# A change to a kernel

A Trainium2 kernel in raw Bass. Each change is traced through the code before it is run; then its result is given, and at the end why.

## The inputs

From the reference program:

~~~python
D_MODEL = 2048
BATCH = 1
SEQ = 256
DEPTH = 2
CTX_LEN = 256
GRID_W = 64
EPS = 1e-6
POOL_WINDOWS = (2, 4, 8, 16)
POOL_W = D_MODEL // 2
POOL_GROUP = POOL_W // len(POOL_WINDOWS)
CONV_W = D_MODEL // 2
CONV_K = 3
EVEN_IN = 2 * POOL_W + 4 * CONV_W
HG_DK = 128
HG_HEADS = D_MODEL // HG_DK
HG_DV = D_MODEL // HG_HEADS
HG_K = HG_HEADS * HG_DK
HG_V = HG_HEADS * HG_DV
ODD_IN = 3 * HG_K + 2 * HG_V
CHUNK = 64
N_EVEN = (DEPTH + 1) // 2
N_ODD = DEPTH // 2
ROPE_THETA = 10000.0
ROPE_DIM = 64
Q_BLOCK = 128
NORM_EPS = 1e-6
NEG_INF = -1e30
DA_HEADS = 4
DA_QK_DIM = 64
DA_V_DIM = 128
DA_WIDTH = DA_HEADS * DA_V_DIM
DA_SUBLN_EPS = 1e-5
SW_HEADS = 16
SW_KV_HEADS = 2
SW_HEAD_DIM = 64
SW_WINDOW = 128
SW_WIDTH = SW_HEADS * SW_HEAD_DIM
SW_KV_WIDTH = SW_KV_HEADS * SW_HEAD_DIM
MLA_HEADS = 4
MLA_NOPE_DIM = 128
MLA_ROPE_DIM = 64
MLA_V_DIM = 128
MLA_Q_RANK = 512
MLA_KV_RANK = 512
MLA_WIDTH = MLA_HEADS * MLA_V_DIM
D_MIX = DA_WIDTH + SW_WIDTH + MLA_WIDTH
D_IN = 5952
def setup_inputs(seed=0):
    out = dict(first_inputs(seed))
    for name, value in second_inputs(seed + 1).items():
        if name != "x":
            out[name + "_2"] = value
    return out
def setup_inputs(seed=0):
    import zlib
    import numpy as np
    out = dict(_drawn_inputs(seed))
    spreads = {}
    factors = {'ev_conv_b': 8.0,
     'diff_subln_w_2': 10.553,
     'sink_logits_2': 27.149,
     'mla_q_norm_w_2': 8.0,
     'mla_kv_norm_w_2': 7.73}
    for name, (base, spread) in spreads.items():
        noise = np.random.default_rng([zlib.crc32(name.encode()), seed]).standard_normal(out[name].shape)
        drawn = base * np.exp(spread * noise) if base else spread * noise
        out[name] = __import__('jax').numpy.asarray(drawn.astype(out[name].dtype))
    for name, factor in factors.items():
        out[name] = (out[name] * factor).astype(out[name].dtype)
    return out
~~~

## The kernel

This version passes the check below. Parts that the changes do not touch are left out, as marked.

~~~python
import concourse.bass as bass
from concourse import mybir
from contextlib import ExitStack, contextmanager
import math
import numpy as np
F32 = mybir.dt.float32
F32R = mybir.dt.float32r
I32 = mybir.dt.int32
ACT = mybir.ActivationFunctionType
ALU = mybir.AluOpType
AX = mybir.AxisListType
P = 128
D = 2048
KT = D // P
SEQ = 256
TOK = 2 * SEQ
# ... lines 17 to 30 left out
BLK = 512
# ... lines 32 to 83 left out
class Chain:
    def __init__(self, eng, sem):
        self.eng, self.sem, self.n, self.it, self.stride, self.base = eng, sem, 0, None, 0, 0
# ... lines 87 to 92 left out
    def done(self):
        self.eng.wait_ge(self.sem, self.value())
    @contextmanager
    def loop(self, it, first, count, stride):
        start = self.n
        if isinstance(it, int):
            yield
            return
        self.it, self.stride = it, stride
        self.n = start - first * stride
        base = self.n
        yield
        assert self.n - base == stride, (self.sem, self.n - base)
        self.it = None
        self.n = start + count * stride
# ... lines 108 to 133 left out
    return slice(at, at + n)
def flat_rows(ap):
    names = "abcd"[:len(ap.shape)]
    flat = ap.rearrange(f"{' '.join(names)} -> ({' '.join(names)})") if len(names) > 1 else ap
    return flat.rearrange("(r p) -> r p", p=P)
A_Q, A_K, A_V, A_G, B_Q, B_K, B_G, C_Q, C_KV, C_KR, C_G = 0, 512, 1024, 1536, 2048, 3072, 3328, 4352, 4864, 5376, 5440
BLOCKS = [("cq", 4), ("ckv", 4), ("kvr", 4), ("bq0", 4), ("uq_nope", 1), ("uq_rope", 1), ("ukv_k", 1), ("ukv_v", 1),
          ("bg0", 4), ("bq1", 4), ("bg1", 4), ("aq", 4), ("ak", 4), ("av", 4), ("ag", 4), ("cg", 4)]
COLUMN = {"cq": C_Q, "ckv": C_KV, "bq0": B_Q, "bq1": B_Q + 512, "bg0": B_G, "bg1": B_G + 512, "aq": A_Q, "ak": A_K,
          "av": A_V, "ag": A_G, "cg": C_G}
BNUM = {name: i for i, (name, _) in enumerate(BLOCKS)}
BLOCK_OF = [i for i, (_, n) in enumerate(BLOCKS) for _ in range(n)]
NPROJ = len(BLOCK_OF)
HYB_LOADS = [{"kvr": 4, "uq_nope": 4, "uq_rope": 4, "ukv_k": 4, "ukv_v": 4}.get(BLOCKS[b][0], 1) for b in BLOCK_OF] + [1] * 16
PAIRS = [("m", 0), ("m", 1)] + [("b", i) for i in range(8)] + [("a", i) for i in range(4)]
NPAIR = len(PAIRS)
AFTER = {7: ["move cq"], 11: ["norm cq"], 15: ["move ckv"], 19: ["norm ckv"], 23: ["move kvr"], 25: ["turn kvr"],
         31: ["move bq0"], 33: ["turn bq0", "move uq_nope"], 35: ["move uq_rope"], 37: ["turn uq_rope", "move ukv_k"],
         39: ["move ukv_v"], 59: ["turn bq1"], 75: ["turn aq"], 83: ["turn ak"], 103: ["move cg"]}
for _n in range(NPAIR):
    _at = 41 + 4 * _n + (4 if PAIRS[_n][0] == "a" else 0)
    for _what, _h in (("score", _at), ("flip", _at + 3), ("weigh", _at + 5)):
        AFTER.setdefault(_h, []).append(f"{_what} {_n}")
for _h, _name in ((48, "bg0"), (56, "bq1"), (64, "bg1"), (72, "aq"), (80, "ak"), (88, "av"), (96, "ag")):
    AFTER.setdefault(_h, []).append(f"move {_name}")
USE45 = [x for i in sorted(AFTER) for x in AFTER[i] if x.split()[0] in ("norm", "score", "weigh")]
USE67 = [x for i in sorted(AFTER) for x in AFTER[i] if x.split()[0] in ("turn", "flip")]
TURNS = [x.split()[1] for i in sorted(AFTER) for x in AFTER[i] if x.startswith("turn")]
YT = KT // 2
TWO_PI = 6.283185307179586
PI_HI = 6.28125
PI_MID = float(np.float32(TWO_PI - PI_HI))
# ... lines 166 to 172 stand in the diff
        def sb(name, shape, dt=F32):
            return ctx.enter_context(nc.sbuf_tensor(name, shape, dt))
        def sem(name):
            return ctx.enter_context(nc.semaphore(name))
        raw = sb("raw", [P, RAW, 4 * BLK])
        wh = sb("wh", [P, SPL, 4 * BLK], F32R)
        wl = sb("wl", [P, SPL, 4 * BLK], F32R)
        hTh = sb("hTh", [P, KT, TOK], F32R)
        hTl = sb("hTl", [P, KT, TOK], F32R)
        cst = sb("cst", [P, NCONST])
        prm = sb("prm", [P, 4 * P])
        adaT = sb("adaT", [P, 96, 2])
        s4 = sb("s4", [P, P], F32R)
        dg = sb("dg", [P, 4, P])
        small = sb("small", [P, 512])
        arena = sb("arena", [P, ARENA])
        ps = ctx.enter_context(nc.psum_tensor("ps", [P, 8, BLK], F32))
        x_save = nc.dram_tensor("x_save", (SEQ, D), F32, kind="Internal").ap()
        def C(name, n=None):
            w = dict(CONSTS)[name] if n is None else n
            return cst[:, CCOL[name]:CCOL[name] + w]
        ident, ones = C("ident"), C("ones")
        eps = C("eps")[:, 0:1]
        def area(at, *dims):
            n = int(np.prod(dims))
            v = arena[:, at:at + n]
            if len(dims) == 2:
                v = v.rearrange("p (a b) -> p a b", a=dims[0])
            if len(dims) == 3:
                v = v.rearrange("p (a b c) -> p a b c", a=dims[0], b=dims[1])
            return v
        X4 = area(0, 4, D)
# ... lines 205 to 211 left out
        PO = area(S0 + 6 * FLAT + 2 * TOK, 2, TOK)
        INV = area(S0 + 6 * FLAT + 4 * TOK, TOK)
        PW = area(S0 + 6 * FLAT + 5 * TOK, 2, 256)
        AROW = dg[:, :, :].rearrange("p a b -> p (a b)")
        GE = PO
        CX, CB, CC = area(S0, TOK), area(S0 + TOK, TOK), area(S0 + 2 * TOK, TOK)
        CT = area(S0 + 3 * TOK, 2, SEQ)
        CG, CE = area(S0 + 4 * TOK, TOK), INV
        U = area(S0 + 5 * TOK, 2, SEQ + 2)
# ... lines 221 to 225 left out
        Z, R, B = (area(W1 + 2 * TOK * i, 2, TOK) for i in range(3))
# ... lines 227 to 241 left out
        M = 2 * D
# ... lines 243 to 248 left out
        SR, TM = area(M + 7680, 2, BLK), area(M + 8704, 2, SEQ)
# ... lines 250 to 294 left out
        s_raw = [sem(f"raw_arrived{i}") for i in range(RAW)]
        s_load = sem("load_step")
        s_hi, s_lo, s_used = sem("high_ready"), sem("low_ready"), sem("chunk_used")
        s_dve, s_act = sem("dve_step"), sem("act_step")
        s_cst, s_prow, s_prT, s_prm = sem("const_arrived"), sem("param_rows"), sem("param_turned"), sem("param_ready")
        s_sil, s_s4h, s_s4 = sem("silu_ready"), sem("silu_high"), sem("silu_split")
        s_arow, s_adaP, s_adaT = sem("ada_row"), sem("ada_turned"), sem("ada_ready")
        s_mod = sem("mod_ready")
        s_xin = sem("x_arrived")
        s_rs, s_dg = sem("rstd_ready"), sem("diag_ready")
        s_sqp, s_ssq = sem("squares_taken"), sem("squares_added")
        s_pt, s_ph, s_phi, s_plo = sem("h_turned"), sem("h_ready"), sem("h_high"), sem("h_low")
        s_pg, s_pv = sem("pool_gate_moved"), sem("pool_moved")
        s_inv, s_po, s_mix, s_py = sem("pool_consts"), sem("pooled"), sem("pool_mixed"), sem("pool_out")
        s_ce, s_cx, s_cv = sem("conv_gate_moved"), sem("conv_moved"), sem("conv_out")
        s_yh, s_yl = sem("y_high"), sem("y_low")
        s_gd, s_gb, s_gbe = sem("gate_diag"), sem("gate_spread"), sem("gate_moved")
        s_oe = sem("out_moved")
        s_xr, s_xa, s_save = [sem(f"residual_arrived{i}") for i in range(2)], sem("residual_added"), sem("x_saved")
        s_out = sem("result_stored")
        s_hev = sem("head_moved")
        s_f, s_ln, s_b, s_ex, s_kdr = sem("forget_ready"), sem("log_forget"), sem("decay_summed"), sem("decay_exp"), sem("keys_ready")
        s_vT, s_v, s_kT, s_kd = sem("v_turned"), sem("v_ready"), sem("k_turned"), sem("k_moved")
        s_ds, s_st, s_scp, s_sc = sem("state_steps"), sem("states_ready"), sem("scores"), sem("scores_masked")
        s_o, s_osq, s_sq, s_rso, s_y1 = sem("head_summed"), sem("head_squared"), sem("squares_summed"), sem("head_rstd"), sem("head_out")
        s_sgr = sem("head_gate")
        s_l1 = sem("layer1_region_free")
        s_pos, s_posf, s_posT, s_ang, s_sin = sem("positions"), sem("positions_float"), sem("positions_turned"), sem("angles"), sem("sines")
        s_lp, s_lam, s_lamx = sem("layer_params"), sem("lambda_parts"), sem("lambda_exp")
        s_bm = [sem(f"block_moved{i}") for i in range(2)]
        s_45, s_67 = sem("banks45_read"), sem("banks67_read")
        s_qs, s_qd, s_qn, s_qh, s_qhi, s_qlo = sem("rank_stats"), sem("rank_diag"), sem("rank_turned"), sem("rank_scaled"), sem("rank_high"), sem("rank_low")
# ... lines 327 to 333 stand in the diff
        adaw = a["ada_w"].rearrange("l (c t p) n -> l c p t n", t=4, p=P)
        evw = a["ev_w_in"][0]
        w_out0 = a["ev_w_out"][0].rearrange("(c t p) n -> c p t n", t=4, p=P)
        @block.sync
        def _(sp):
            def load(ch, pieces):
                sp.wait_ge(s_lo, ch.half(1) - 2 * RAW)
                sp.sem_inc(s_load, 1)
                for dst, src in pieces:
                    sp.dma_start(dst, src).then_inc(s_raw[ch.raw], 16)
            def slot4(ch):
                return raw[:, ch.raw, :].rearrange("p (t n) -> p t n", t=4)
            with sp.Fori(0, 8) as b:
                for c in range(4):
                    ch = st.chunk("ada", b, c)
                    load(ch, [(slot4(ch), adaw[0, c][:, :, bass.ds(b * BLK, BLK)])])
            for g in range(4):
                for i in range(12):
                    ch = st.chunk("pool", g, i)
                    if i in POOL_AT:
                        c = POOL_AT.index(i)
                        load(ch, [(raw[:, ch.raw, t * BLK:(t + 1) * BLK].rearrange("p (a n) -> p a n", a=2),
                                   evw[(4 * c + t) * P:(4 * c + t + 1) * P, 0:2 * POOL_W]
                                   .rearrange("p (a n) -> p a n", a=2)[:, :, g * 256:(g + 1) * 256]) for t in range(4)])
                    else:
                        c = POOL_ADA.index(i)
                        b = 8 + 2 * g + c // 4
                        load(ch, [(slot4(ch), adaw[b // 12, c % 4][:, :, (b % 12) * BLK:(b % 12 + 1) * BLK])])
            with sp.Fori(0, 8) as j:
                for c in range(4):
                    ch = st.chunk("conv", j, 2 * c)
                    load(ch, [(raw[:, ch.raw, t * BLK:(t + 1) * BLK].rearrange("p (a n) -> p a n", a=4),
# ... lines 366 to 369 left out
            with sp.Fori(0, 2) as i:
# ... lines 371 to 374 left out
            with sp.Fori(0, HEADS) as h:
# ... lines 376 to 388 left out
            with sp.Fori(0, 2) as L:
# ... lines 390 to 414 left out
        def _(act):
# ... lines 416 to 434 left out
            nc.scalar.activation(sile, prm[:, 0:32], ACT.Exp, scale=-1.0).then_inc(s_sil, 1)
# ... lines 436 to 439 left out
            nc.scalar.activation(lbt, lbt, ACT.Exp).then_inc(s_sil, 1)
            def inverse_rms(n, T):
                act.wait_ge(s_ssq, n)
                step(nc.scalar.activation(rs[:, 0:T], ssq[:, 0:T], ACT.Ln, scale=1.0 / D, bias=eps)).done()
                nc.scalar.activation(rs[:, 0:T], rs[:, 0:T], ACT.Exp, scale=-0.5).then_inc(s_rs, 1)
# ... lines 445 to 450 left out
                    step(nc.scalar.activation(ps[:, 2 * (u % 4):2 * (u % 4) + 2, :], X[:, u // 2, f].rearrange("p (a b) -> p a b", a=2),
                                              ACT.Square, accum_out=part[:, u:u + 1]))
                step.done()
                act.sem_inc(s_sqp, 1)
            def y_squares(T, bank, n, SQ):
                for t in range(T):
                    step(nc.scalar.activation(SQ, ps[:, bank + t, :], ACT.Square, accum_out=part[:, 4 * t + n:4 * t + n + 1])).done()
                    act.sem_inc(s_sqp, 1)
            for c in range(4):
                hi(st.chunk("ada", 0, c))
            act.wait_ge(s_xin, 64)
            for t in range(4):
                step(nc.scalar.activation(ps[:, 0:4, :], X4[:, t, :].rearrange("p (a b) -> p a b", a=4), ACT.Square,
                                          accum_out=ssq[:, t:t + 1])).done()
            act.sem_inc(s_ssq, 1)
            for c in range(4):
                hi(st.chunk("ada", 1, c))
            inverse_rms(1, 4)
            with act.Fori(2, 8) as b:
                for c in range(4):
                    hi(st.chunk("ada", b, c))
            def high_h(r, hb, n, split):
                for k in range(KT):
                    act.wait_ge(s_ph, r * KT + (k + 1))
                    nc.scalar.activation(hTh[:, k, 0:n], hb[:, k % 4, 0:n], ACT.Copy).then_inc(s_phi, 1)
                    split(k)
            hi(st.chunk("pool", 0, 0))
            hi(st.chunk("pool", 0, 1))
            high_h(0, HB, TOK, lambda k: None)
            def pool_move(g):
                if g:
                    act.wait_ge(s_po, g)
# ... lines 483 to 489 stand in the diff
            for g in range(4):
                for i in range(0 if g else 2, 12):
                    ch = st.chunk("pool", g, i)
                    if i == 0:
                        hi(ch, halves=(0,))
                        if g:
                            pool_move(g - 1)
                        hi(ch, halves=(1,))
                        if g:
                            pool_consts(g - 1)
                    else:
                        hi(ch)
            hi(st.chunk("conv", 0, 0), halves=(0,))
            pool_move(3)
            hi(st.chunk("conv", 0, 0), halves=(1,))
            pool_consts(3)
            for i in range(1, 8):
                hi(st.chunk("conv", 0, i))
            def conv_move(j):
                act.wait_ge(s_used, st.chunk("conv", j, 6).half(1))
# ... lines 510 to 516 stand in the diff
                hi(st.chunk("conv", j, 0), halves=(1,))
                for i in range(1, 8):
                    hi(st.chunk("conv", j, i))
            def high_y(k, Yk, n):
                nc.scalar.activation(hTh[:, k, 0:n], Yk, ACT.Copy).then_inc(s_yh, 1)
            hi(st.chunk("out0", 0, 0))
            conv_move(7)
            for k in range(8):
                high_y(k, Y0[:, k, :], TOK)
            hi(st.chunk("out0", 0, 1))
            act.wait_ge(s_cv, 9)
            for k in range(8, KT):
                high_y(k, Y0[:, k, :], TOK)
            def spread(r, q, v, G):
                act.wait_ge(s_gb, r + 1)
                nc.scalar.activation(G[:, v, q * BLK:(q + 1) * BLK], ps[:, 6 + r % 2, :], ACT.Copy).then_inc(s_gbe, 1)
            def load_x(u, src, XR):
                act.dma_start(XR[:, u % 2, :], src(u // 2)[:, (u % 2) * (D // 2):(u % 2 + 1) * (D // 2)]).then_inc(s_xr[u % 2], 16)
            def residual(T, src, XR, base):
                for u in range(2, 2 * T):
                    act.wait_ge(s_xa, base + (u - 1))
                    load_x(u, src, XR)
            def out_split(name, i, before):
                for m in range(before, 16):
                    hi(st.chunk(name, i, m))
            x_of = lambda t: (a["x"][0] if t < 2 else a["ctx"][0])[(t % 2) * P:(t % 2 + 1) * P, :]
            for u in range(2):
                load_x(u, x_of, XR0)
            spreads = {2: (0, 1, 2), 3: (3, 4, 5, 6), 4: (7,)}
            for m in range(2, 16):
                hi(st.chunk("out0", m // 8, m % 8))
                for r in spreads.get(m, ()):
# ... lines 549 to 566 left out
            def head(h, split, comp=True, fin=True):
                split(0)
                if comp:
                    act.wait_ge(s_used, st.chunk("hg", h, 0).half(1) - 2)
                    act.wait_ge(s_kdr, h * 2)
                    for d in range(2):
                        nc.scalar.activation(Z[:, d, :], ps[:, d, :], ACT.Exp, scale=-1.0).then_inc(s_hev, 1)
# ... lines 574 to 577 left out
                    nc.scalar.activation(GH, ps[:, 3, SEQ:TOK], ACT.Exp, scale=-1.0).then_inc(s_hev, 1)
# ... lines 579 to 582 left out
                def decays(d):
# ... lines 584 to 586 left out
                    nc.scalar.activation(R[:, d, :], R[:, d, :], ACT.Exp)
                    nc.scalar.activation(QD[:, d, :], B[:, d, 0:SEQ], ACT.Exp)
                    nc.scalar.activation(KI[:, d, :], B[:, d, 0:SEQ], ACT.Exp, scale=-1.0)
                    nc.scalar.activation(DEC[:, d, :], last, ACT.Exp).then_inc(s_ex, 1)
# ... lines 591 to 612 left out
            def head_rms(h):
                act.wait_ge(s_sq, h)
                step(nc.scalar.activation(RH, pQ, ACT.Ln, scale=1.0 / P, bias=eps)).done()
                nc.scalar.activation(RH, RH, ACT.Exp, scale=-0.5).then_inc(s_rso, 1)
# ... lines 617 to 627 left out
            with act.Fori(2, HEADS) as h, step.loop(h, 2, HEADS - 2, 1):
# ... lines 629 to 658 left out
            def hyb_layer(L):
                count = lambda total, n: L * total + n
                banks = lambda b: ps[:, 2 * (b % 2):2 * (b % 2) + 2, :]
# ... lines 662 to 665 left out
                hyb_split(L, 1)
                high_h(L + 2, HBN, SEQ, lambda k: hyb_split(L, {8: 2, 13: 3}[k]) if k in (8, 13) else None)
                for i, n in enumerate(("q1", "k1", "q2", "k2")):
                    act.dma_start(LQ[:, i, :], a[f"diff_lambda_{n}_2"][bass.ds(L, 1), :].rearrange("o n -> (o n)").partition_broadcast(P)).then_inc(s_lp, 16)
                act.dma_start(SUB, a["diff_subln_w_2"][bass.ds(L, 1), :].rearrange("o n -> (o n)").partition_broadcast(P)).then_inc(s_lp, 16)
                act.dma_start(SNK, a["sink_logits_2"][bass.ds(L, 1), :].rearrange("o n -> (o n)").partition_broadcast(P)).then_inc(s_lp, 16)
                act.wait_ge(s_save, L * 32 + 64)
                def read67(x):
                    return count(len(USE67), USE67.index(x) + 1)
                def done(i):
                    b = BLOCK_OF[i]
                    act.wait_ge(s_used, st.chunk("hyb", L, i).half(1))
                    return b, BLOCKS[b][0]
                def move(name, i):
                    b, _ = done(i)
                    if name in ("cq", "ckv"):
                        v = ("cq", "ckv").index(name)
                        dst = (SR, VC)[v]
                        for t in range(2):
                            step(nc.scalar.activation(dst[:, t, :], banks(b)[:, t, :], ACT.Square, accum_out=qss[:, 2 * v + t:2 * v + t + 1])).done()
                        nc.scalar.activation(dst, banks(b), ACT.Copy).then_inc(s_bm[b % 2], 1)
                        step(nc.scalar.activation(qrs[:, 2 * v:2 * v + 2], qss[:, 2 * v:2 * v + 2], ACT.Ln, scale=1.0 / 512, bias=eps)).done()
                        nc.scalar.activation(qrs[:, 2 * v:2 * v + 2], qrs[:, 2 * v:2 * v + 2], ACT.Exp, scale=-0.5).then_inc(s_qs, 1)
                    elif name in ("uq_nope", "ukv_k"):
                        dst = QN if name == "uq_nope" else KN
                        nc.scalar.activation(dst.rearrange("p (a b) c -> p a b c", a=2), banks(b).rearrange("p a (b c) -> p a b c", b=2),
                                             ACT.Copy).then_inc(s_bm[b % 2], 1)
                    elif name in ("ukv_v", "av"):
                        nc.scalar.activation(VC if name == "ukv_v" else AV, banks(b), ACT.Copy).then_inc(s_bm[b % 2], 1)
                    elif name[1] == "g":
                        if name != "cg":
                            act.wait_ge(s_tn, count(len(TURNS), TURNS.index({"bg0": "uq_rope", "bg1": "bq1", "ag": "ak"}[name]) + 1))
# ... lines 698 to 704 stand in the diff
                        act.wait_ge(s_qh, count(8, 4 * v + k + 1))
                        nc.scalar.activation(hTh[:, 4 * v + k, SEQ:TOK], HQ[:, k, :], ACT.Copy).then_inc(s_qhi, 1)
                def turn_move(name):
                    act.wait_ge(s_tn, count(len(TURNS), TURNS.index(name) + 1))
                    if name == "kvr":
                        nc.scalar.activation(KR, ps[:, 7, 0:SEQ], ACT.Copy)
                        src, dst = ps[:, 6, :].rearrange("p (a b) -> p a b", a=2), BK
                    elif name == "uq_rope":
                        src, dst = ps[:, 6, :].rearrange("p (a b) -> p a b", a=2), QR
                    else:
                        src = ps[:, 6:8, :].rearrange("p x (a b) -> p x a b", a=2)
                        dst = {"bq0": BQ[:, 0:4, :], "bq1": BQ[:, 4:8, :], "aq": AQ, "ak": AK}[name].rearrange("p (x a) b -> p x a b", x=2)
                    nc.scalar.activation(dst, src, ACT.Copy).then_inc(s_67, 1)
                def score(n):
                    act.wait_ge(s_nm, count(NPAIR, n + 1))
                    for q, seg in ((0, slice(0, 2 * P)), (1, slice(2 * P, 3 * P))):
                        for m in range(2):
                            at = 2 * q + m
                            ins = nc.scalar.activation(EX[:, m, seg], EX[:, m, seg], ACT.Exp, bias=NM[:, at:at + 1], accum_out=LS[:, at:at + 1])
                    if PAIRS[n][0] == "b":
                        ins = nc.scalar.activation(ES, ES, ACT.Exp)
                    ins.then_inc(s_e, 1)
                def flip(n):
                    act.wait_ge(s_fl, count(NPAIR, n + 1))
                    if n:
                        act.wait_ge(s_W, count(NPAIR, n))
                    k = 1 if PAIRS[n][0] == "a" else 2
                    nc.scalar.activation(PT[:, 0:k, :], ps[:, 6:6 + k, 0:3 * P], ACT.Copy).then_inc(s_67, 1)
                def weigh(n):
                    kind, h = PAIRS[n]
                    if kind == "a":
                        act.wait_ge(s_W, count(NPAIR, n + 1))
# ... lines 737 to 739 left out
                        step(nc.scalar.activation(ors, oss, ACT.Ln, scale=1.0 / P, bias=C("eps")[:, 1:2])).done()
                        nc.scalar.activation(ors, ors, ACT.Exp, scale=-0.5).then_inc(s_os, 1)
# ... lines 742 to 753 left out
                for i in range(6, 2 * NPROJ):
                    if i + 3 < 2 * NPROJ:
                        hyb_split(L, (i + 3) // 2, ((i + 3) % 2,))
                    if i == 8:
                        act.wait_ge(s_lam, count(1, 1))
                        nc.scalar.activation(lamt[:, 0:2], lamt[:, 0:2], ACT.Exp).then_inc(s_lamx, 1)
# ... lines 760 to 780 left out
            with act.Fori(0, 2) as L, step.loop(L, 0, 2, ACT_STEPS):
                hyb_layer(L)
        @block.tensor
        def _(pe):
# ... lines 785 to 827 left out
            with pe.Fori(1, 8) as b:
# ... lines 829 to 868 left out
            for g in range(4):
                if g:
                    pe.wait_ge(s_pg, g)
# ... lines 872 to 896 left out
            pe.wait_ge(s_pg, 4)
# ... lines 898 to 905 left out
            with pe.Fori(1, 8) as j:
                pe.wait_ge(s_ce, j)
# ... lines 908 to 953 left out
            def head_proj(h, c, banks):
                ch = st.chunk("hg", h, c)
                order = [(t, f) for t in range(2) for f in range(5)] if c or not banks else [(t, f) for f in range(5) for t in range(2)]
                for t, f in order:
# ... lines 958 to 960 left out
                    if f == 0 and not banks:
                        ahead(1, X4, 4, k)
                    w = slice(t * 2 * BLK + f * P, t * 2 * BLK + (f + 1) * P)
                    if k == 0 and banks and f < 4:
# ... lines 965 to 1043 left out
            with pe.Fori(2, HEADS) as h:
# ... lines 1045 to 1075 left out
            def hyb_layer(L):
# ... lines 1077 to 1133 left out
                def norm(name):
# ... lines 1135 to 1137 left out
                    src = (SR, VC)[v]
# ... lines 1139 to 1144 left out
                def turn_block(name):
                    free67("turn " + name)
                    pe.wait_ge(s_rr, count(len(TURNS), TURNS.index(name) + 1))
                    src, n = (KS, 3) if name == "kvr" else (SR, 2 if name == "uq_rope" else 4)
# ... lines 1149 to 1240 left out
            with pe.Fori(0, 2) as L:
                hyb_layer(L)
        @block.vector
        def _(dve):
# ... lines 1245 to 1265 left out
            step(nc.vector.reciprocal(sile, sile)).done()
# ... lines 1267 to 1280 left out
            step(nc.vector.reciprocal(lbs, lbs)).done()
# ... lines 1282 to 1295 left out
            with dve.Fori(1, 8) as b:
# ... lines 1297 to 1326 left out
                            ins = nc.vector.tensor_scalar(hb[:, k % 4, seg], ps[:, 4 + k % 4, seg], A(k, v), B(k, v), ALU.mult, ALU.add)
                    ins.then_inc(s_ph, 1)
                    if k:
                        low(k - 1)
                    split(k)
                low(KT - 1)
            diag(1, 4)
            ada_columns(8)
            dve.wait_ge(s_adaT, 9)
            modulation(0)
            lo(st.chunk("pool", 0, 0))
            lo(st.chunk("pool", 0, 1))
            low_h(0, HB, TOK, lambda k, v: modA[:, k, v:v + 1], lambda k, v: adaT[:, k, v:v + 1], lambda k: None)
            dve.wait_ge(s_plo, KT)
            step(nc.vector.memset(area(S0, 2 * FLAT), 0.0)).done()
            def rows(buf, r, at=0):
                return buf[:, :, r * LATROW + PAD + at:r * LATROW + PAD + at + GRID_W]
            def pool_out(g):
                dve.wait_ge(s_mix, g + 1)
                for o in range(2):
                    ins = nc.vector.scalar_tensor_tensor(out=Y0[:, 2 * g + o, :], in0=ps[:, 6 + o, :],
                                                         scalar=pcol("ev_pool_scale", 2 * g + o), in1=G2[:, o, :],
                                                         op0=ALU.mult, op1=ALU.mult)
                ins.then_inc(s_py, 1)
            def pool_v(g):
                dve.wait_ge(s_used, st.chunk("pool", g, POOL_AT[3]).half(1))
                if g:
                    dve.wait_ge(s_po, g)
                for t in range(2):
                    nc.vector.tensor_copy(V[:, t, 0:4 * LATROW].rearrange("p (r c) -> p r c", r=4)[:, :, PAD:PAD + GRID_W],
                                          ps[:, t, 0:SEQ].rearrange("p (r c) -> p r c", r=4))
                    ins = nc.vector.tensor_copy(V[:, t, 4 * LATROW + PAD:4 * LATROW + PAD + SEQ], ps[:, t, SEQ:TOK])
# ... lines 1359 to 1366 stand in the diff
                step(nc.vector.memset(area(S0 + 2 * FLAT, 2 * FLAT), 0.0)).done()
                step(nc.vector.tensor_copy(SA[:, :, 4 * LATROW:FLAT], V[:, :, 4 * LATROW:FLAT]))
                if w == 2:
                    step(nc.vector.tensor_copy(rows(SA, 0), rows(V, 0)))
                    for r in range(1, 4):
                        step(nc.vector.tensor_tensor(rows(SA, r), rows(V, r), rows(V, r - 1), ALU.add))
                else:
                    step(nc.vector.tensor_tensor(rows(SA, 0), rows(V, 0), rows(V, 1), ALU.add))
                    step(nc.vector.tensor_tensor(rows(SB_, 0), rows(V, 2), rows(V, 3), ALU.add)).done()
                    if w == 4:
                        step(nc.vector.tensor_tensor(rows(SA, 1), rows(SA, 0), rows(V, 2), ALU.add))
                        step(nc.vector.tensor_tensor(rows(SA, 2), rows(SA, 0), rows(SB_, 0), ALU.add))
                        step(nc.vector.tensor_tensor(rows(SA, 3), rows(SB_, 0), rows(V, 1), ALU.add))
                    else:
                        for r in (1, 2, 3):
                            step(nc.vector.tensor_tensor(rows(SA, r), rows(SA, 0), rows(SB_, 0), ALU.add))
                        step(nc.vector.tensor_tensor(rows(SA, 0), rows(SA, 0), rows(SB_, 0), ALU.add))
                step.done()
            def pool_means(g, w):
                src, dst, span, n = S0 + 2 * FLAT, S0 + 4 * FLAT, 1, 2 * FLAT
                while span < w:
                    n -= span
                    step(nc.vector.tensor_tensor(area(dst, n), area(src, n), area(src + span, n), ALU.add)).done()
                    src, dst, span = dst, src, 2 * span
                W = area(src, 2, FLAT)
                dve.wait_ge(s_inv, 32 * (g + 1))
                PL = PO[:, :, 0:SEQ].rearrange("p a (r c) -> p a r c", r=4)
                lat = W[:, :, 0:4 * LATROW].rearrange("p a (r c) -> p a r c", r=4)[:, :, :, PAD - w // 2:PAD - w // 2 + GRID_W]
                latv = V[:, :, 0:4 * LATROW].rearrange("p a (r c) -> p a r c", r=4)[:, :, :, PAD:PAD + GRID_W]
                c0 = 4 * LATROW + PAD
                for t in range(2):
                    step(nc.vector.tensor_tensor(PL[:, t], lat[:, t], INV[:, 0:SEQ].rearrange("p (r c) -> p r c", r=4), ALU.mult))
                    step(nc.vector.tensor_tensor(PO[:, t, SEQ:TOK], W[:, t, c0 - w // 2:c0 - w // 2 + SEQ], INV[:, SEQ:TOK], ALU.mult))
                step.done()
                for t in range(2):
                    step(nc.vector.tensor_tensor(PL[:, t], PL[:, t], latv[:, t], ALU.subtract))
                    ins = nc.vector.tensor_tensor(PO[:, t, SEQ:TOK], PO[:, t, SEQ:TOK], V[:, t, c0:c0 + SEQ], ALU.subtract)
                ins.then_inc(s_po, 1)
            for g in range(4):
                for i in range(0 if g else 2, 12):
                    if i == 0 and g:
                        pool_v(g - 1)
                    lo(st.chunk("pool", g, i))
                    if i == 1 and g:
                        ada_row(8 + 2 * g, st.chunk("pool", g - 1, 11))
                        pool_gate(g - 1)
                        pool_rows(g - 1, POOL_WINDOWS[g - 1])
                    if i == 4 and g:
                        ada_columns(8 + 2 * g)
                        pool_means(g - 1, POOL_WINDOWS[g - 1])
                    if i == 6:
                        ada_row(9 + 2 * g, st.chunk("pool", g, 5))
                    if i == 9:
                        ada_columns(9 + 2 * g)
                    if i == 10 and g:
                        pool_out(g - 1)
            def conv_mix(j):
                dve.wait_ge(s_ce, j + 1)
                dve.wait_ge(s_cx, j + 1)
                w0, w1, w2 = (prm[:, bass.ds(PCOL["ev_conv_w"] + 8 * i + j, 1)] for i in range(3))
# ... lines 1427 to 1435 stand in the diff
                step(nc.vector.tensor_tensor(CT, CT, v3(CB), ALU.mult)).done()
                nc.vector.tensor_tensor(Y0[:, bass.ds(8 + j, 1), :].rearrange("p a b -> p (a b)"), CT.rearrange("p a b -> p (a b)"), CG,
                                        ALU.mult).then_inc(s_cv, 1)
            def conv_x(j):
                dve.wait_ge(s_used, st.chunk("conv", j, 6).half(1))
                dve.wait_ge(s_cv, j + 1)
                nc.vector.tensor_copy(CX, ps[:, 0, :])
                nc.vector.tensor_copy(CB, ps[:, 1, :]).then_inc(s_cx, 1)
            pool_v(3)
            for i in range(8):
                lo(st.chunk("conv", 0, i))
                if i == 1:
                    ada_row(16, st.chunk("pool", 3, 11))
                    pool_gate(3)
                    pool_rows(3, POOL_WINDOWS[3])
                if i == 3:
                    ada_columns(16)
                    pool_means(3, POOL_WINDOWS[3])
                if i == 6:
                    pool_out(3)
# ... lines 1456 to 1462 stand in the diff
                ada_row(j + 16, st.chunk("conv", j - 1, 7))
                conv_mix(j - 1)
                lo(st.chunk("conv", j, 2))
                lo(st.chunk("conv", j, 3))
                ada_columns(j + 16)
                for i in range(4, 8):
                    lo(st.chunk("conv", j, i))
            def low_y(k, Yk, n, base):
                dve.wait_ge(s_yh, base + k + 1)
                nc.vector.tensor_tensor(hTl[:, k, 0:n], Yk, hTh[:, k, 0:n].bitcast(F32), ALU.subtract).then_inc(s_yl, 1)
            def gate_scale(l):
                g = prm[:, PCOL["post_g"] + KT * l:PCOL["post_g"] + KT * (l + 1)]
                step(nc.vector.tensor_tensor(gp, adaT[:, 48 * l + 2 * KT:48 * l + 3 * KT, :], g.unsqueeze(2).broadcast_to([P, KT, 2]),
                                             ALU.mult)).done()
            def gate_diag(r):
                q, v = r % 4, r // 4 % 2
                if r:
                    dve.wait_ge(s_gb, r)
                nc.vector.tensor_tensor(dg[:, :, :], ident.unsqueeze(1).broadcast_to([P, 4, P]),
                                        gp[:, 4 * q:4 * q + 4, v].unsqueeze(2).broadcast_to([P, 4, P]), ALU.mult).then_inc(s_gd, 1)
            conv_x(7)
            lo(st.chunk("out0", 0, 0))
            for k in range(4):
                low_y(k, Y0[:, k, :], TOK, 0)
            ada_row(24, st.chunk("conv", 7, 7))
            conv_mix(7)
            for k in range(4, 8):
                low_y(k, Y0[:, k, :], TOK, 0)
            lo(st.chunk("out0", 0, 1))
            for k in range(8, KT):
                low_y(k, Y0[:, k, :], TOK, 0)
            ada_columns(24)
# ... lines 1495 to 1564 left out
            def head(h, split, comp=True, fin=True):
                def bound(x, d):
                    return x[:, bass.ds(h + (d * KT - 1), 1)]
                def gates(d, between):
# ... lines 1569 to 1571 left out
                    step(nc.vector.reciprocal(R[:, d, :], R[:, d, :])).done()
# ... lines 1573 to 1634 left out
                step(nc.vector.reciprocal(GH, GH)).done()
# ... lines 1636 to 1645 left out
            with dve.Fori(2, HEADS) as h, step.loop(h, 2, HEADS - 2, 25):
# ... lines 1647 to 1668 left out
            def hyb_layer(L):
                count = lambda total, n: L * total + n
                banks = lambda b: ps[:, 2 * (b % 2):2 * (b % 2) + 2, :]
# ... lines 1672 to 1701 left out
                def move(name, i):
                    b = BNUM[name]
                    dve.wait_ge(s_used, st.chunk("hyb", L, i).half(1))
                    if name in ("cq", "ckv"):
                        v = ("cq", "ckv").index(name)
                        dve.wait_ge(s_qs, count(2, v + 1))
                        for t in range(2):
                            ins = nc.vector.tensor_scalar(DQ[:, 2 * v + t, :], ident, qrs[:, 2 * v + t:2 * v + t + 1], None, ALU.mult)
                        ins.then_inc(s_qd, 1)
                    elif name == "kvr":
                        dve.wait_ge(s_qn, count(2, 2))
                        kv = banks(b)[:, :, 0:320].rearrange("p t (h d) -> p t h d", d=64)
                        ks = KS.rearrange("p t (h r d) -> p t h r d", h=3, r=2)
                        step(rope(kv[:, :, 0:2], ks[:, :, 0:2, 0], 2)).done()
                        step(rope(kv[:, :, 4:5], ks[:, :, 2:3, 0], 1)).done()
                        nc.vector.tensor_copy(BV, banks(b)[:, :, P:2 * P]).then_inc(s_bm[b % 2], 1)
                        for t in range(2):
                            ins = nc.vector.tensor_copy(ks[:, t, :, 1], ks[:, t, :, 0])
                        ins.then_inc(s_rr, 1)
                    elif name in ("bq0", "bq1", "aq", "ak", "uq_rope"):
                        heads = 4 if name == "uq_rope" else 8
                        at = TURNS.index(name)
                        dve.wait_ge(s_tn, count(len(TURNS), at))
                        if name in ("bq1", "aq"):
                            gate = BNUM["bg0" if name == "bq1" else "bg1"]
                            dve.wait_ge(s_bm[gate % 2], count(len(BLOCKS) // 2, gate // 2 + 1))
                        v = lambda x: x[:, :, 0:64 * heads].rearrange("p t (h d) -> p t h d", d=64)
                        ins = rope(v(banks(b)), v(SR), heads)
                        step(ins).done()
                        dve.sem_inc(s_bm[b % 2], 1)
                        dve.sem_inc(s_rr, 1)
                    elif name[1] == "g":
                        g = ("bg0", "bg1", "ag", "cg").index(name)
# ... lines 1735 to 1742 stand in the diff
                            dve.wait_ge(s_45, count(len(USE45), USE45.index("weigh 11" if name == "ag" else "weigh 1") + 1))
                            n = 2 * P if name == "ag" else BLK
                            step(nc.vector.tensor_tensor(SR, banks(b), SR, ALU.mult)).done()
                            if n < BLK:
                                step(nc.vector.tensor_copy(y[:, :, n:], SR[:, :, n:]))
                            nc.vector.tensor_tensor(y[:, :, 0:n], y[:, :, 0:n], SR[:, :, 0:n], ALU.mult).then_inc(s_bm[b % 2], 1)
                def norm(name):
                    v = ("cq", "ckv").index(name)
                    w = PCOL["mla_q_norm_w_2"] if v == 0 else PCOL["mla_kv_norm_w_2"]
                    dve.wait_ge(s_qn, count(2, v + 1))
                    if v:
                        dve.wait_ge(s_qlo, count(8, 4))
                    for k in range(4):
                        ins = nc.vector.tensor_scalar(HQ[:, k, :], ps[:, 4 + k // 2, (k % 2) * SEQ:(k % 2 + 1) * SEQ],
                                                      prm[:, bass.ds(L * 4 + (w + k), 1)], None, ALU.mult)
                        ins.then_inc(s_qh, 1)
                    dve.wait_ge(s_qh, count(8, 4 * v + 4))
                    dve.sem_inc(s_45, 1)
                    for k in range(4):
                        dve.wait_ge(s_qhi, count(8, 4 * v + k + 1))
                        nc.vector.tensor_tensor(hTl[:, 4 * v + k, SEQ:TOK], HQ[:, k, :], hTh[:, 4 * v + k, SEQ:TOK].bitcast(F32),
                                                ALU.subtract).then_inc(s_qlo, 1)
                def score(n):
                    kind, h = PAIRS[n]
                    scale = 192 ** -0.5 if kind == "m" else 64 ** -0.5
                    dve.wait_ge(s_S, count(NPAIR, n + 1))
                    if n:
                        dve.wait_ge(s_fl, count(NPAIR, n))
                    mask = C("band") if kind == "b" else C("causal")
                    step(nc.vector.scalar_tensor_tensor(out=EX[:, :, 0:2 * P], in0=ps[:, 4:6, 0:2 * P], scalar=scale,
                                                        in1=mask.unsqueeze(1).broadcast_to([P, 2, 2 * P]), op0=ALU.mult, op1=ALU.add))
                    nc.vector.scalar_tensor_tensor(out=EX[:, :, 2 * P:3 * P], in0=ps[:, 4:6, 2 * P:3 * P], scalar=scale,
# ... lines 1775 to 1786 left out
                def flip(n):
# ... lines 1788 to 1793 left out
                    ins = nc.vector.reciprocal(RL, LS)
# ... lines 1795 to 1877 left out
            with dve.Fori(0, 2) as L, step.loop(L, 0, 2, DVE_STEPS):
# ... lines 1879 to 1902 left out
~~~

## The check

Each version is built for the chip and then run in the instruction-level simulator with its race detector on. The run must end, and the outputs must be finite and agree with the reference within bounds. A version can fail by a data race, a semaphore race, a deadlock, NaN or inf, wrong values, a read of memory that it has not written, or a refusal by the build. The simulator fills memory that was never written with NaN and refuses most reads of bytes that still belong to an earlier tile.

## Change 1, to the kernel above

~~~diff
--- before.py
+++ after.py
@@ -166,7 +166,7 @@
 PI_LO = TWO_PI - PI_HI - PI_MID
 ROUND = 12582912.0
 ACT_STEPS = 32
-DVE_STEPS = 131
+DVE_STEPS = 123
 def first_block_and_hybrid(nc, a):
     ctx = ExitStack()
     with ctx:
@@ -327,7 +327,7 @@
         s_rr, s_tn = sem("roped"), sem("block_turned")
         s_S, s_nm, s_e, s_p = sem("scored"), sem("max_ready"), sem("exp_ready"), sem("probs_ready")
         s_fl, s_W, s_os = sem("probs_flipped"), sem("weighed"), sem("head_norm_ready")
-        s_gx = sem("gate_exp")
+        s_gx = sem("gate_sigmoid")
         s_yt, s_yth, s_ytl = sem("y_turned"), sem("y_turned_high"), sem("y_turned_low")
         s_gl, s_ld = sem("post_norm_arrived"), sem("layer_done")
         block = ctx.enter_context(nc.Block())
@@ -483,7 +483,7 @@
                     act.wait_ge(s_py, g)
                 act.wait_ge(s_used, st.chunk("pool", g, POOL_AT[3]).half(1))
                 nc.scalar.activation(G2, ps[:, 2:4, :], ACT.Copy)
-                nc.scalar.activation(GE, ps[:, 2:4, :], ACT.Exp, scale=-1.0).then_inc(s_pg, 1)
+                nc.scalar.activation(GE, ps[:, 2:4, :], ACT.Sigmoid).then_inc(s_pg, 1)
             def pool_consts(g):
                 act.dma_start(INV, a["inv"][g]).then_inc(s_inv, 16)
                 act.dma_start(PW, a["ev_pool_w"][0, g].rearrange("(a p) o -> p a o", p=P)).then_inc(s_inv, 16)
@@ -510,7 +510,7 @@
                 act.wait_ge(s_cv, j + 1)
                 nc.scalar.activation(CC, ps[:, 2, :], ACT.Copy)
                 nc.scalar.activation(CG, ps[:, 3, :], ACT.Copy)
-                nc.scalar.activation(CE, ps[:, 3, :], ACT.Exp, scale=-1.0).then_inc(s_ce, 1)
+                nc.scalar.activation(CE, ps[:, 3, :], ACT.Sigmoid).then_inc(s_ce, 1)
             with act.Fori(1, 8) as j:
                 hi(st.chunk("conv", j, 0), halves=(0,))
                 conv_move(j - 1)
@@ -698,7 +698,7 @@
                         else:
                             before = BNUM["ag"]
                             act.wait_ge(s_bm[before % 2], count(len(BLOCKS) // 2, before // 2 + 1))
-                        nc.scalar.activation(SR, banks(b), ACT.Exp, scale=-1.0).then_inc(s_gx, 1)
+                        nc.scalar.activation(SR, banks(b), ACT.Sigmoid).then_inc(s_gx, 1)
                 def norm(name):
                     v = ("cq", "ckv").index(name)
                     for k in range(4):
@@ -1359,8 +1359,6 @@
                 ins.then_inc(s_pv, 1)
             def pool_gate(g):
                 dve.wait_ge(s_pg, g + 1)
-                step(nc.vector.tensor_scalar(GE, GE, 1.0, None, ALU.add)).done()
-                step(nc.vector.reciprocal(GE, GE)).done()
                 step(nc.vector.tensor_tensor(G2, G2, GE, ALU.mult)).done()
             def pool_rows(g, w):
                 dve.wait_ge(s_pv, g + 1)
@@ -1427,9 +1425,7 @@
                 bias = prm[:, bass.ds(PCOL["ev_conv_b"] + j, 1)]
                 v3 = lambda x: x.rearrange("p (a b) -> p a b", a=2)
                 step(nc.vector.tensor_tensor(U[:, :, 1:SEQ + 1], v3(CC), v3(CX), ALU.mult))
-                step(nc.vector.tensor_scalar(CE, CE, 1.0, None, ALU.add)).done()
                 step(nc.vector.tensor_scalar(CT, U[:, :, 0:SEQ], w0, bias, ALU.mult, ALU.add))
-                step(nc.vector.reciprocal(CE, CE)).done()
                 step(nc.vector.scalar_tensor_tensor(out=CT, in0=U[:, :, 1:SEQ + 1], scalar=w1, in1=CT, op0=ALU.mult, op1=ALU.add))
                 step(nc.vector.tensor_tensor(CG, CG, CE, ALU.mult)).done()
                 step(nc.vector.scalar_tensor_tensor(out=CT, in0=U[:, :, 2:SEQ + 2], scalar=w2, in1=CT, op0=ALU.mult, op1=ALU.add)).done()
@@ -1456,7 +1452,7 @@
             dve.wait_ge(s_po, 4)
             dve.wait_ge(s_py, 4)
             nc.vector.memset(U, 0.0).then_inc(s_cv, 1)
-            with dve.Fori(1, 8) as j, step.loop(j, 1, 7, 8):
+            with dve.Fori(1, 8) as j, step.loop(j, 1, 7, 6):
                 conv_x(j - 1)
                 lo(st.chunk("conv", j, 0))
                 lo(st.chunk("conv", j, 1))
@@ -1735,8 +1731,6 @@
                         dve.wait_ge(s_gx, count(4, g + 1))
                         col = {"bg0": 512, "bg1": 1024, "ag": 0, "cg": 1536}[name]
                         y = Yt[:, :, col:col + BLK]
-                        step(nc.vector.tensor_scalar(SR, SR, 1.0, None, ALU.add)).done()
-                        step(nc.vector.reciprocal(SR, SR)).done()
                         if name[0] == "b":
                             nc.vector.tensor_tensor(y, banks(b), SR, ALU.mult).then_inc(s_bm[b % 2], 1)
                         else:
~~~

### Trace

1. The hunks, in order.
- `DVE_STEPS` goes from 131 to 123; it is the stride of the DVE `step` chain in the hybrid loop.
- `s_gx` gets a new label only.
- `pool_move`: ACT writes `GE` (alias of `PO`) from `ps[:, 2:4, :]` with Sigmoid instead of Exp; it still increments `s_pg`.
- `conv_move`: the same for `CE` (alias of `INV`) from `ps[:, 3, :]`, with `s_ce`.
- Hybrid ACT `move`: the same for `SR` from `banks(b)`, with `s_gx`.
- `pool_gate`: two chained DVE steps on `GE` are removed, each with `.done()`.
- `conv_mix`: two chained steps on `CE` are removed, each with `.done()`; `U`, `CT` and `CG` are the neighbours.
- The conv loop stride goes from 8 to 6.
- Hybrid DVE `move`: two chained steps on `SR` are removed, each with `.done()`.

2. Do the counts agree? The old `conv_mix` held eight `step(...)` calls: the `U` product, the `CE` add, the `CT` first tap, the reciprocal, the `w1` tap, the `CG` product, the `w2` tap and the `CB` product. That equals the old stride of 8. Two are removed and 6 remain, so `assert self.n - base == stride` holds. The hybrid branch `name[1] == "g"` runs for bg0, bg1, ag and cg, so 4 × 2 = 8 steps go, and 131 − 8 = 123. `pool_gate` runs in Python loops, where the chain counts itself. `ACT_STEPS` is untouched, since the three changed activations are not chained. The new `s_gx` label duplicates no printed name.

3. Is the arithmetic kept? The old path formed 1/(1 + exp(−x)), which is the sigmoid of x. Sigmoid is among the ScalarE activation functions, and the operands (PSUM in, SBUF out, fp32) are those of the Exp it replaces. The Trainium skill ("ScalarE: Activation LUTs") gives sigmoid a budget of 40 ULP against 400 for exp, so the values are no worse.

4. `pool_gate`: which waits left with the removed lines? Two `.done()` waits on the DVE chain. The remaining `tensor_tensor(G2, G2, GE, ALU.mult)` reads only ACT outputs, behind `dve.wait_ge(s_pg, g + 1)`. For g = 0 and g = 3 the waits are 1 and 4, met by the Sigmoid's own increment. No DVE instruction now writes `GE` before this read, and the product keeps its `.done()` ahead of `pool_rows`. The later writes to `PO` in `pool_means` come after that wait. The DVE-to-DVE dependence on `GE` has gone with its producers.

5. Hybrid DVE `move`: `dve.wait_ge(s_gx, count(4, g + 1))` stays, with values 1 to 4 for L = 0 and 5 to 8 for L = 1. For bg0 and bg1, `tensor_tensor(y, banks(b), SR, ALU.mult)` reads `SR`, written by the ACT Sigmoid that raises `s_gx`. The bank read by ACT is finished by then, so the DVE read of `banks(b)` does not overlap it. For ag and cg the in-place product on `SR` keeps its `.done()`. Did the removed waits also cover earlier DVE accesses to `Yt`? Earlier writers of those columns lie in left-out lines, so this is not decided here.

6. `conv_mix` after the change, with the chain value n at entry:
- n+1: `tensor_tensor(U[:, :, 1:SEQ + 1], v3(CC), v3(CX), ALU.mult)`, no `.done()`; it writes columns 1 to 256 of `U`.
- n+2: `tensor_scalar(CT, U[:, :, 0:SEQ], w0, bias, ALU.mult, ALU.add)`, no `.done()`; it reads columns 0 to 255 of `U` and writes `CT`.
- n+3: `scalar_tensor_tensor(out=CT, in0=U[:, :, 1:SEQ + 1], scalar=w1, in1=CT, ...)`, no `.done()`; it reads `U` and `CT`, writes `CT`.
- n+4: `tensor_tensor(CG, CG, CE, ALU.mult)` with `.done()`, the first wait, for n+4.
- n+5 and n+6 each carry `.done()`.

7. What ordered n+2 after n+1 before? The old order was the `U` product, then `step(nc.vector.tensor_scalar(CE, CE, 1.0, None, ALU.add)).done()`, then the `CT` tap. `done` runs `self.eng.wait_ge(self.sem, self.value())`, so the wait was for the count that included the `U` product's increment. That wait served two ends: it fenced `CE` for the reciprocal, and it fenced `U` for the tap. Other printed code uses the same pattern: in `pool_means` several `step(...)` calls are followed by one `step.done()` before their outputs are read. The body of `step(...)` itself is left out; the printed class shows a wait only in `done`.

8. Does anything order them now? Between the two lines there is no instruction and no wait. The waits at the head of `conv_mix`, `s_ce` and `s_cx`, precede the `U` write and cannot cover it. Columns 1 to 255 of both halves of `U` are written by one DVE instruction and read by the next. The Trainium skill ("VectorE: DVE Perf Modes") warns that the pipeline drain does not make a same-engine read-after-write safe: with no semaphore between two consecutive DVE operations, the reader saw stale tail columns. It names a semaphore or one intervening DVE operation as remedies, and the change took away both. This is an unordered write and read of SBUF.

9. A second pair: n+2 writes `CT` and n+3 reads it as `in1=CT`. The wait between them was `step(nc.vector.reciprocal(CE, CE)).done()`, also removed. The same line covered the read of `U[:, :, 1:SEQ + 1]` at n+3. Both dependences now stand without a wait. The read at n+5 of `CT` and `U[:, :, 2:SEQ + 2]` is still behind the `.done()` at n+4.

10. Trips: j = 1 calls `conv_mix(0)` after `s_ce` ≥ 1 and `s_cx` ≥ 1; j = 4 calls `conv_mix(3)` with waits of 4; j = 7 calls `conv_mix(6)`; `conv_mix(7)` follows the loop. Every call issues n+1, n+2 and n+3 back to back. On the first call `U` holds zeros from `nc.vector.memset(U, 0.0)`, so the bytes are written and the read is not of unwritten memory. The ACT writes to `CC`, `CG` and `CE` still wait on `s_cv` ≥ j + 1, raised by the last instruction of the previous `conv_mix`.

11. Weighing: the strides are consistent, so the build assertion and the chain waits should hold, and Sigmoid is legal and equal in value. The pool section, which runs first, keeps its waits. The missing waits in `conv_mix` are absent on every schedule and are met at `conv_mix(0)`, before the hybrid layers with their undecided `Yt` question. The race detector is expected to report the read of `U[:, :, 0:SEQ]` against the write of `U[:, :, 1:SEQ + 1]` first, with the `CT` pair right behind it. The forecast is a data race.

Verdict before the run: it fails with a data race (chance of passing: 6 in 100).

### Result

The version failed with a data race.

~~~text
RaceCondition: Single-core race (core 0)
READ(arena) without proper synchronization with prior op WRITE(arena) which is DVE instruction #390, but this READ is only synchronized with DVE instructions through #384.
Prior Instruction I-11880 : DVE TensorTensor wait:S[conv_moved]>=R[DVE_DVE___fori_11841_i_snap_11844] out=[dt.float32@arena_set+10753:[[14848, 128], [258, 2], [1, 256]]] in=[dt.float32@arena_set+9216:[[14848, 128], [1, 512]], dt.float32@arena_set+8192:[[14848, 128], [1, 512]]] op=AluOpType.mult  update:S[dve_step]++1
Current Instruction I-11881 : DVE TensorScalarPtr out=[dt.float32@arena_set+9728:[[14848, 128], [1, 512]]] in=[dt.float32@arena_set+10752:[[14848, 128], [258, 2], [1, 256]], dt.float32@prm_set:R[DVE_tmp_11886][[512, 128], [1, 1]], dt.float32@prm_set:R[DVE_tmp_11892][[512, 128], [1, 1]]] op0=AluOpType.mult reverse0=False op1=AluOpType.add reverse1=False apply_transpose=False is_tensor_scalar_addr=False is_scalar_tensor_tensor=False is_tensor_tensor_scan=False negate_second_output=False  update:S[dve_step]++1
~~~

## Trying a fix

Steps 7 and 8 found this fault, step 9 its sibling. I-11880, DVE #390, is the `U` product; I-11881, the first `CT` tap, is ordered only through #384. Both lines need `.done()` themselves, since the removed `CE` waits ordered them; adding no step keeps stride 6.

~~~diff
--- before.py
+++ after.py
@@ -1425,6 +1425,6 @@
                 bias = prm[:, bass.ds(PCOL["ev_conv_b"] + j, 1)]
                 v3 = lambda x: x.rearrange("p (a b) -> p a b", a=2)
-                step(nc.vector.tensor_tensor(U[:, :, 1:SEQ + 1], v3(CC), v3(CX), ALU.mult))
-                step(nc.vector.tensor_scalar(CT, U[:, :, 0:SEQ], w0, bias, ALU.mult, ALU.add))
+                step(nc.vector.tensor_tensor(U[:, :, 1:SEQ + 1], v3(CC), v3(CX), ALU.mult)).done()
+                step(nc.vector.tensor_scalar(CT, U[:, :, 0:SEQ], w0, bias, ALU.mult, ALU.add)).done()
                 step(nc.vector.scalar_tensor_tensor(out=CT, in0=U[:, :, 1:SEQ + 1], scalar=w1, in1=CT, op0=ALU.mult, op1=ALU.add))
                 step(nc.vector.tensor_tensor(CG, CG, CE, ALU.mult)).done()
~~~

Each `.done()` waits for the increment of its own producer before the next reader starts, so the `U` and `CT` pairs are ordered. Waits add no increments, so strides 6 and 123 still hold. The `pool_gate` and gated `SR` products depend on `s_pg` and `s_gx`. What remains is a race in the hybrid layers over `Yt` in left-out lines, or a Sigmoid result out of bounds; both look unlikely. Chance of passing: 90 in 100.

The patched version passed the check.

The run confirms that the two waits, with the counts unchanged, are enough for this check; the patched version was not run on a chip. The patch cures the fault and keeps Sigmoid. It gives up the back-to-back issue of the first three steps. "Both lines need `.done()` themselves" is too strong for `CT`: the `CG` product, with its `.done()`, could stand before the `w1` tap, if the `w1` tap then had its own `.done()` for the `w2` tap, which reads `CT`. No run tested either wait alone.

## Why change 1 failed

The deciding rule is in the Trainium skill ("VectorE: DVE Perf Modes"): the pipeline drain does not make a read after a write on the same engine safe. Stale reads were measured on trn2 between consecutive DVE operations with no semaphore, so nothing guarantees this order on a chip either (not run). Before the change, the `.done()` of the `CE` add protected `U`, and that of the reciprocal protected `CT`.

The trace in hindsight. Four side remarks do not hold as written, and none touched the verdict. Step 4 says that no DVE instruction writes `GE` before the read, but `pool_means(g - 1)` writes `PO`, its alias, earlier; `act.wait_ge(s_po, g)` puts that write ahead of the Sigmoid. Step 3 infers from the ULP budgets that the values are no worse, but those budgets are stop criteria for generating the tables, not typical error; the patched version shows only that the values stay within bounds. In step 10 the wait of `conv_move(0)` is met by the memset of `U`, not by an earlier `conv_mix`. Step 11 says that the pool section keeps its waits, but `pool_gate` lost two, as step 4 lists; what it keeps is the wait on `s_pg` and the `.done()` of the product. Steps 7 and 8 decided it. The counts recount: 8 − 2 = 6 and 131 − 4 × 2 = 123. The second fault of step 9, on `CT`, was not reported (not run on its own); the patched version does not have it. Step 7 rested on the left-out body of `step(...)`; the message shows both instructions incrementing `dve_step` and the reader carrying no wait. Step 5 left `Yt` open on left-out lines; the patched version adds waits in `conv_mix` alone, and the checker raised nothing on `Yt`.

To carry over. When a change deletes instructions from one engine's stream in raw Bass, list the waits that go with them, and check every dependence that those waits covered, whether or not its two instructions are now adjacent, including those on buffers that the deleted lines never named.
